# A change to a kernel

A Trainium2 kernel in raw Bass. Each change is traced through the code before it is run; then its result is given, and at the end why.

## The inputs

From the reference program:

~~~python
D_MODEL = 1024
BATCH = 1
SEQ = 1024
DEPTH = 1
HEAD_DIM = 64
Q_BLOCK = 128
EPS = 1e-6
A_HEADS = 8
A_W = A_HEADS * HEAD_DIM
B_HEADS = 8
B_W = B_HEADS * HEAD_DIM
B_Q_RANK = 256
B_KV_RANK = 128
IDX_HEADS = 8
IDX_DIM = 32
IDX_TOPK_MAX = 256
C_GROUPS = ((128, 1), (512, 4), (2048, 16))
C_HEADS_PER_GROUP = 4
C_HEADS = C_HEADS_PER_GROUP * len(C_GROUPS)
C_W = C_HEADS * HEAD_DIM
IN_WIDTHS = (A_W, A_W, A_W, A_HEADS, A_W,
             B_Q_RANK, B_KV_RANK, IDX_DIM, IDX_HEADS, B_W,
             C_W, C_W, C_W, C_W,
             D_MODEL, D_MODEL, D_MODEL)
D_IN = sum(IN_WIDTHS)
kernel_name = "hybrid_fox_dsa_dilated_gated"
F32 = jnp.float32
_drawn_inputs = setup_inputs
def setup_inputs(seed: int = 0) -> dict:
    key = jax.random.key(seed)
    ks = jax.random.split(key, 16)
    nrm = lambda k, shape, fan_in: jax.random.normal(k, shape, F32) * (fan_in ** -0.5)
    return {
        "x": jax.random.normal(ks[0], (BATCH, SEQ, D_MODEL), F32),
        "norm_g": 1.0 + 0.05 * jax.random.normal(ks[1], (DEPTH, D_MODEL), F32),
        "w_in": nrm(ks[2], (DEPTH, D_MODEL, D_IN), D_MODEL),
        "b_forget": 1.0 + 0.5 * jax.random.normal(ks[3], (DEPTH, A_HEADS), F32),
        "g_cq": 1.0 + 0.05 * jax.random.normal(ks[4], (DEPTH, B_Q_RANK), F32),
        "w_uq": nrm(ks[5], (DEPTH, B_Q_RANK, B_W), B_Q_RANK),
        "w_uq_idx": nrm(ks[6], (DEPTH, B_Q_RANK, IDX_HEADS * IDX_DIM), B_Q_RANK),
        "g_ckv": 1.0 + 0.05 * jax.random.normal(ks[7], (DEPTH, B_KV_RANK), F32),
        "w_ukv": nrm(ks[8], (DEPTH, B_KV_RANK, 2 * HEAD_DIM), B_KV_RANK),
        "w_a": nrm(ks[9], (DEPTH, A_W, D_MODEL), A_W),
        "w_b": nrm(ks[10], (DEPTH, B_W, D_MODEL), B_W),
        "w_c": nrm(ks[11], (DEPTH, C_W, D_MODEL), C_W),
        "w_o": nrm(ks[12], (DEPTH, D_MODEL, D_MODEL), D_MODEL),
        "final_g": 1.0 + 0.05 * jax.random.normal(ks[13], (D_MODEL,), F32),
    }
def setup_inputs(seed=0):
    import zlib
    import numpy as np
    out = dict(_drawn_inputs(seed))
    spreads = {}
    factors = {'g_ckv': 6.884}
    for name, (base, spread) in spreads.items():
        noise = np.random.default_rng([zlib.crc32(name.encode()), seed]).standard_normal(out[name].shape)
        drawn = base * np.exp(spread * noise) if base else spread * noise
        out[name] = __import__('jax').numpy.asarray(drawn.astype(out[name].dtype))
    for name, factor in factors.items():
        out[name] = (out[name] * factor).astype(out[name].dtype)
    return out
~~~

## The kernel

This version passes the check below. Parts that the changes do not touch are left out, as marked.

~~~python
from contextlib import ExitStack
import numpy as np
import concourse.bass as bass
from concourse import mybir
P = 128
D = 1024
T = 1024
KC = D // P
TB = T // P
HALF = 512
HD = 64
A_HEADS, B_HEADS, C_HEADS, IDX_HEADS = 8, 8, 12, 8
IDX_DIM = 32
TOPK = 256
PICKS = 6
BY_ACT = (4, 5)
EPS = 1e-6
SCALE = HD ** -0.5
C_GROUPS = ((128, 1), (512, 4), (2048, 16))
NEG = -1e30
CAUSAL = -1e38
WIDTHS = (("qa", 512), ("ka", 512), ("va", 512), ("fa", 8), ("za", 512), ("cq", 256), ("ckv", 128), ("kidx", 32),
          ("widx", 8), ("zb", 512), ("qc", 768), ("kc", 768), ("vc", 768), ("zc", 768), ("ga", D), ("gb", D), ("gc", D))
COL, at = {}, 0
# ... lines 25 to 29 left out
ALU = mybir.AluOpType
ACTF = mybir.ActivationFunctionType
RAW = 3
SPL = 3
EARLY = 1
RATE_B = 0.84
PTS = 4
RELUS = 3
IDX_BLOCKS = ((7,), (6,), (5,), (4,), (3, 2))
SHARES = 3
PW = 432
NCH = {"a": 4, "b": 4, "c": 6}
def c_slope(h):
    return float(np.float32(2.0 ** (-8.0 * (h + 1) / C_HEADS)))
def build_plan():
# ... lines 45 to 47 left out
    def use(b):
        uses[b] += 1
        return b, uses[b] - 1
    def ring():
        count["ring"] += 1
        return use(2 + count["ring"] % 2)
    def nxt(name, n=1):
        count[name] += n
        return count[name] - n
    def step(kind, **kw):
        plan.append((kind, kw))
        return kw
    later, defer = [], [False]
    def flush_later():
        while later:
            later.pop(0)()
    soon = []
    def flush_soon():
        while soon:
            soon.pop(0)()
    def split(br, c):
        for t in range(2):
            z = step("z_split", c=c, th=t, zn=count["z"] - 2 + t, hs=nxt("hs"), br=br)
            last_split[br, t] = z["hs"]
    def multiply(br, c, th):
        step("z_product", br=br, c=c, th=th, zn=nxt("z"), held=last_split.get((br, th)))
    def shared(br, c):
        for th in range(2):
            step("z_shared", br=br, c=c, th=th, zn=nxt("z"), held=last_split.get((br, th)))
        split(br, c)
    def tile_pieces(kind, c, src, chunks=KC, parts=1, **kw):
# ... lines 79 to 95 left out
        for base in range(0, chunks, 4):
# ... lines 97 to 112 left out
    def tile(*args, **kw):
        for _ in tile_pieces(*args, **kw):
            pass
    fill, owed = [], [0.0]
    def pump(pieces):
        waiting = len(soon)
        owed[0] += pieces
        while owed[0] >= 1 and fill:
            owed[0] -= 1
            flush_later()
            try:
                next(fill[0])
            except StopIteration:
                fill.pop(0)
                owed[0] += 1
                continue
            while waiting and soon:
                waiting -= 1
                soon.pop(0)()
        while waiting and soon:
            waiting -= 1
            soon.pop(0)()
        if not fill:
            owed[0] = 0.0
    def flush():
        while fill:
            pump(1)
        flush_later()
        flush_soon()
    picking = [("bit", n) for n in range(32)] + [("bound", 0), ("above", 0), ("above", 1), ("count", 0), ("equal", 0), ("equal", 1)]
    picking += [(kind, i) for i in range(2, TB) for kind in ("ties", "mask")]
    def pick():
        if picking:
            kind, n = picking.pop(0)
            step(kind, n=n)
    def pair_run(units, before, rate):
        n = len(units)
        defer[0] = True
        for s in range(n + 2):
            for f in before.get(s, []):
                f()
            def logits():
                x = units[s]
                x["slots"] = 2 if x["W"] > HALF else 1
                x.update(S=nxt("S", x["slots"]), L=nxt("L", 2), unit=nxt("unit"))
                units_seen.append(x)
                plan.append(("logits", x))
            def turn(x, groups):
                for g in x["groups"][groups]:
                    g.update(use=ring(), tp=nxt("tp"))
                    unit_of_tp.append(x)
                step("turn", unit=x, groups=groups)
            between = s < n and s >= 1 and units[s - 1]["W"] > HALF
            if s < n and not between:
                logits()
            if s >= 2:
                units[s - 2]["pv"] = ring()
                plan.append(("pv", units[s - 2]))
            if 1 <= s <= n:
                x = units[s - 1]
                parts = [(hh, c) for hh in range(2) for c in range(x["W"] // P)]
                x["groups"] = [dict(parts=parts[g0:g0 + 4]) for g0 in range(0, len(parts), 4)]
                if between:
                    turn(x, slice(0, 2))
                    logits()
                    turn(x, slice(2, None))
                else:
                    turn(x, slice(0, None))
            if s < n:
                plan.append(("exp", units[s]))
                if units[s]["br"] == "c" and s % 2 == 1:
                    pick()
            x = units[min(s, n - 1)]
            if s < n and x["br"] == "a" and x["ch"] == NCH["a"] - 1 and x["b"] in (5, 6):
                step("q_split", ch=0, half=x["b"] - 5)
            if s < n and x["br"] == "b" and x["ch"] and x["b"] == 2:
                step("q_split", ch=x["ch"], half=1)
            if s < n and x["br"] == "b" and x["ch"] + 1 < NCH["b"] and x["b"] == 6:
                step("q_split", ch=x["ch"] + 1, half=0)
            if x["br"] == "b" and s == 0:
                next(fill[0])
                owed[0] = 0.5
            elif x["br"] != "b" and s >= n:
                pump(1 if s == n else 0)
            elif x["br"] == "a" and x["ch"] == NCH["a"] - 1:
                pump(1 if x["b"] >= 3 else 0)
            elif x["br"] == "c" and x["ch"] in (0, NCH["c"] - 1):
                pump(1.25 if x["ch"] == 0 else 1.375)
            else:
                pump(2 * rate)
            flush_later()
        defer[0] = False
    def attend(br, after):
        units, before = [], {}
        for ch in range(NCH[br]):
            def next_fill(ch=ch):
                if br != "c" or ch:
                    flush()
                    fill.extend(qkv(br, ch + 1) if ch + 1 < NCH[br] else after())
            def v_turns(ch=ch):
                for half in range(2):
                    tiles["V" + br, ch, half] = ring()
                    step("v_turn", br=br, ch=ch, half=half, use=tiles["V" + br, ch, half])
            at = len(units)
            before.setdefault(at, []).append(next_fill)
            if br == "c" and ch == 0:
                before.setdefault(2, []).append(lambda: step("gates"))
                before.setdefault(4, []).append(lambda: step("gate_sums", u=[ring(), ring()]))
            before.setdefault(at + 1, []).append(v_turns)
            if br == "a":
                for h in range(2 * ch, 2 * ch + 2) if ch else ():
                    before.setdefault(at - 7 + 2 * (h % 2), []).append(lambda h=h: step("gate_row", h=h))
            for b in range(TB):
                W = {0: P * min(b + 1, 2), 1: P * (b % 2 + 1), 2: P}[ch // 2] if br == "c" else P * (b + 1)
                units.append(dict(br=br, ch=ch, b=b, W=W))
        pair_run(units, before, 0.8)
    def qkv(br, ch, parts=1):
        return [tile_pieces(w + br, ch, "h", parts=parts) for w in "qkv"]
    def share_turns(br):
        for half in range(2):
            step("share_turn", br=br, half=half, use=ring())
    def merge(br):
        n = NCH[br]
        early = EARLY if br == "a" else 0
        for c in range(early, n):
            for piece, _ in enumerate(tile_pieces("z" + br, c, "h", br=br)):
                if early and c == early + 2 and piece == 0:
                    later.append(lambda: soon.append(lambda: shared(br, 0)))
                    if not defer[0]:
                        flush_later()
                yield
        yield from tile_pieces("g" + br, 0, "h", br=br)
        for c in range(KC):
            ahead = {KC - 3: (KC - 2, KC - 1), KC - 2: (), KC - 1: ()} if br == "b" else {KC - 1: ()}
            for g in ahead.get(c, (c + 1,)):
                yield from tile_pieces("g" + br, g, "h", br=br)
            for th, _ in enumerate(tile_pieces("w" + br, c, "y", chunks=n, br=br, gate=tiles["g" + br, c])):
                if br == "b" and c >= KC - 3:
                    step("m_split", chunk=2 * (c - KC + 3) + th)
                yield
    step("phase", name="x")
    def x_pair(first, kp):
        step("x_turn", parts=[(2 * kp, first, 2), (2 * kp + 1, first, 2)], use=use(kp), hs=nxt("hs"))
    def x_turns(chunks):
        for kc in chunks:
            step("x_turn", parts=[(kc, TB // 2, 4)], use=use(kc % 4), hs=nxt("hs"))
    def turn_back(half, parts, free=None):
        for i, part in enumerate(parts):
            a = step("back", half=half, part=part, use=use(i % 4) if free else ring())
            if part < 3:
                a["hs"] = nxt("hs")
    def tokens(tb, chunks=range(KC)):
        step("tokens", tb=tb, chunks=chunks)
# ... lines 266 to 301 left out
    def project(kind, c, th):
        if kind == "b_q":
            step(kind, c=c, th=th, u=ring())
        else:
            step(kind, c=c, th=th, u=ring(), hs=nxt("hs"))
            low[kind, c] = count["hs"]
    pump(2)
    for th in range(2):
        project("i_q", 0, th)
    for h in range(2):
        step("i_stage", h=h, low=low["i_q", 0])
    pump(2)
    step("b_k", u=[ring(), ring()], hs=nxt("hs", 2))
    pump(2)
    step("b_v", u=[ring()])
    for h in range(IDX_HEADS):
        def end():
            if h in (1, 2):
                project("i_q", 1, h - 1)
            pump(1)
        beside = [lambda: project("b_q", h // 2, h % 2), lambda: None, lambda: pump(1), lambda: None, end]
        for k, (rows, other) in enumerate(zip(IDX_BLOCKS, beside)):
            step("i_dots", h=h, rows=rows, S=nxt("S"), n=h * len(IDX_BLOCKS) + k)
            other()
        if h + 2 < IDX_HEADS:
            step("i_stage", h=h + 2, low=low["i_q", (h + 2) // 4])
    step("phase", name="c")
    attend("c", lambda: qkv("a", 0) + [merge("c")])
    step("phase", name="c_stats")
    for g in range(3):
        for half in range(2):
            step("stat_turn", g=g, half=half, use=ring())
    pump(1)
    step("stat_back", use=ring())
    defer[0] = True
    pump(2)
    share_turns("c")
    next(fill[0])
    defer[0] = False
    step("phase", name="c_merge")
    flush_later()
    shares_done = False
    while fill:
        pump(1)
        a = next(a for kind, a in reversed(plan) if kind == "block")
        b = blocks[a["n"]]
        if b["kind"] == "wc" and not shares_done:
            shares_done = True
            for h in range(2):
                step("gate_row", h=h)
        if a["th"] == 0 and (b["kind"] == "gc" or b["base"] == 0 and (b["kind"] == "wc" or b["c"] in (2, 4))):
            pick()
    flush()
    assert not picking
    step("phase", name="a")
    attend("a", lambda: [tile_pieces("ea", c, "h") for c in range(EARLY)] + [merge("a")])
    step("phase", name="b")
    defer[0] = True
    next(fill[0])
    share_turns("a")
    pair_run([dict(br="b", ch=ch, b=b, W=(b + 1) * P) for ch in range(NCH["b"]) for b in range(TB)], {}, RATE_B)
    flush()
    step("phase", name="b_merge")
    fill.append(merge("b"))
    pump(2)
    share_turns("b")
    flush()
    step("phase", name="o")
    first_wo = len(blocks)
    for half in range(2):
        for cc in range(KC):
            blocks.append(dict(kind="wo", nk=4, c=cc, half=half))
    step("final", first=first_wo, uses=list(uses), S=count["S"])
    users = [a for kind, a in plan if kind in ("z_product", "z_shared")]
    for k, a in enumerate(users):
        a["k"] = k
        a["share"] = ("share", dict(br=a["br"], c=a["c"], th=a["th"], k=k, after=users[k - SHARES]["zn"] if k >= SHARES else None))
    ordered = []
    for kind, a in plan:
        ordered.append((kind, a))
        if kind == "share_turn" and a["half"]:
            ordered += [x["share"] for x in [x for x in users if x["br"] == a["br"]][:SHARES]]
        if kind in ("z_product", "z_shared") and a["k"] + SHARES < len(users) and users[a["k"] + SHARES]["br"] == a["br"]:
            ordered.append(users[a["k"] + SHARES]["share"])
    plan = ordered
    return plan, blocks, dict(unit_of_tp=unit_of_tp, units=units_seen, tiles=tiles, first_wo=first_wo)
def hybrid_layer_kernel(nc, x, norm_g, w_in, b_forget, g_cq, w_uq, w_uq_idx, g_ckv, w_ukv, w_a, w_b, w_c, w_o, final_g,
# ... lines 389 to 391 left out
    with ExitStack() as ctx:
        def sb(name, shape, dt=F32, es=ctx):
            return es.enter_context(nc.sbuf_tensor(name, shape, dt))
        def psum(name, cols):
            return ctx.enter_context(nc.psum_tensor(name, [P, cols], F32))
        def sem(name):
            return ctx.enter_context(nc.semaphore(name))
        hs = sb("hs", [P, 2, KC, T], F32R)
        def at(kib, name, shape, dt=F32):
            with ExitStack() as es:
                if kib:
                    sb(name + "_below", [P, int(kib * 256)], F32, es)
                return sb(name, shape, dt, es)
        xn, junk = at(0, "xn", [P, TB, D]), at(32, "junk", [P, 2, D])
        cq_hl, ckv_hl = at(0, "cq_hl", [P, 2, 2, T], F32R), at(16, "ckv_hl", [P, 2, T], F32R)
        ix_hl = at(52, "ix_hl", [P, 2, 2, IDX_HEADS * IDX_DIM], F32R)
        uq_hl = at(68, "uq_hl", [P, 2, 2, B_HEADS * HD], F32R)
        iq_hl = [at(56, "iq_hl0", [P, 2, T], F32R), at(76, "iq_hl1", [P, 2, T], F32R)]
        ukv_hl, kidx_hl = at(84, "ukv_hl", [P, 2, 3, HD], F32R), at(36, "kidx_hl", [P, T], F32R)
        pw_raw, pw_hl = at(40, "pw_raw", [P, KC, PW]), at(54, "pw_hl", [P, KC, 2, PW], F32R)
        low_nat, kidx_nat = at(40, "low_nat", [P, TB, 384]), at(86, "kidx_nat", [P, TB, P])
        moments, junk_t = at(82, "moments", [P, 4, TB, 2]), at(82.5, "junk_t", [P, 384])
        f_sum, f_log, f_bias = (at(k, f"f_{k}", [P, TB, A_HEADS]) for k in (84, 84.25, 84.5))
        f_raw, f_cum = at(72, "f_raw", [A_HEADS, T]), at(64, "f_cum", [A_HEADS, T])
        uq_raw, ix_raw = at(90, "uq_raw", [P, 2, B_HEADS * HD]), at(94, "ix_raw", [P, 2, IDX_HEADS * IDX_DIM])
        ukv_raw = at(96, "ukv_raw", [P, 2, HD])
        iq_st, relu_t = at(40, "iq_st", [P, 2, T], F32R), at(86, "relu_t", [P, RELUS, T])
        bq_raw = at(32, "bq_raw", [P, T])
        v_st = at(48, "v_st", [P, TB, HD])
        Y = {"c": at(0, "yc", [P, 6, T]), "a": at(0, "ya", [P, 4, T]), "b": at(64, "yb", [P, 4, T])}
        def hi_lo(kib, name):
            t = at(kib, name, [P, 2, T], F32R)
            return t[:, 0, :], t[:, 1, :]
        def by_turns(tiles, channels):
            return [tiles[ch % len(tiles)] for ch in range(channels)]
        k_c = [hi_lo(k, f"kc{k}") for k in (16, 88, 80)]
        Q = {"c": by_turns([hi_lo(k, f"qc{k}") for k in (24, 36)], NCH["c"]),
             "a": by_turns([hi_lo(k, f"qa{k}") for k in (80, 16)], NCH["a"])}
        K = {"c": [k_c[0], k_c[1], k_c[0], k_c[1], k_c[2],
                   (at(64, "kc_high", [P, T], F32R)[:], at(72, "kc_low", [P, T], F32R)[:])],
             "a": by_turns([hi_lo(k, f"ka{k}") for k in (88, 56)], NCH["a"])}
        V = {"c": [at(k, f"vc{k}", [P, TB, P]) for k in (32, 44)], "a": [at(k, f"va{k}", [P, TB, P]) for k in (68, 24)],
             "b": at(96, "vb", [P, TB, HD])}
        VT = {"c": at(48, "vtc", [P, T]), "a": at(72, "vta", [P, T])}
        PR = {"c": at(52, "pc", [P, 2, 2 * P]), "a": at(28, "pa", [P, 2, T]), "b": at(32, "pb", [P, 2, T])}
        PT = {"c": at(54, "ptc", [P, 4, 4, P]), "a": at(36, "pta", [P, 4, 4, P]), "b": at(40, "ptb", [P, 4, 4, P])}
# ... lines 438 to 448 left out
        YH = {"c": at(0, "ych", [P, 6, T], F32R), "a": at(0, "yah", [P, 4, T], F32R), "b": at(64, "ybh", [P, 4, T], F32R)}
        YL = {"c": at(24, "ycl", [P, 6, T], F32R), "a": at(16, "yal", [P, 4, T], F32R), "b": at(0, "ybl", [P, 4, T], F32R)}
# ... lines 451 to 480 left out
        bank = [psum(f"bank{i}", HALF) for i in range(4)]
# ... lines 482 to 484 left out
        qb_dram = nc.dram_tensor("qb_scratch", [B_HEADS // 2, P, T], F32, kind="Internal").ap()
        kb_dram = nc.dram_tensor("kb_scratch", [P, 2, T], F32R, kind="Internal").ap()
        vb_dram = nc.dram_tensor("vb_scratch", [P, TB, HD], F32, kind="Internal").ap()
        share_dram = {br: nc.dram_tensor(f"share_scratch_{br}", [C_HEADS, T], F32, kind="Internal").ap() for br in "cab"}
        cum_dram = nc.dram_tensor("cum_scratch", [A_HEADS, T], F32, kind="Internal").ap()
        m_dram = nc.dram_tensor("merged_scratch", [KC, P, T], F32, kind="Internal").ap()
# ... lines 491 to 508 left out
        cum_ready, kidx_high, kidx_low = sem("cum_ready"), sem("kidx_high"), sem("kidx_low")
        cum_stored, negc_in = sem("cum_stored"), [sem(f"negc_in{i}") for i in range(4)]
# ... lines 511 to 527 left out
        def full(eng, u):
            eng.wait_ge(bank_full[u[0]], u[1] + 1)
        def freed(eng, u):
            eng.wait_ge(bank_free[u[0]], u[1] + 1)
        def claim(pe, u):
            if u[1]:
                pe.wait_ge(bank_free[u[0]], u[1])
        def phase_end(eng, name, k):
            if name == "pool":
                eng.sem_inc(ended[name], 1)
            else:
                eng.drain().then_inc(ended[name], 1)
            if name != "pe":
                for other in ended:
                    if other != name:
                        eng.wait_ge(ended[other], k)
        def block_done(eng, n):
            if blocks[n]["last"]:
                full(eng, blocks[n]["done"])
            else:
                eng.wait_ge(w_used, sum(not b["last"] for b in blocks[:n + 1]))
# ... lines 549 to 552 left out
            def cols(w, col, width=P):
                return w[rows, col:col + width].rearrange("(k p) c -> p k c", p=P)
# ... lines 555 to 562 left out
        def by_residue(g, t, src, th):
            d = C_GROUPS[g][1]
            n = HALF // d
            return (t.rearrange("p (r x) -> p x r", r=d)[:, n * th:n * th + n, :],
                    src.rearrange("p (x r) -> p x r", r=d))
        def first_key(u):
            if u["br"] != "c":
                return 0
            if u["ch"] // 2 == 1:
                return u["b"] // 2 * 2 * P
            return (u["b"] + 1) * P - u["W"]
        def score_of(i):
            o = P * i * (i + 1) // 2
            return score[:, o:o + P * (i + 1)]
        def wo_of(half, cc):
            return wo_hl[half][:, (cc + KC // 2) % KC]
        def gate_of(br, c, th):
            if br == "b" and c == KC - 1:
                return last_gate[:, th * HALF:(th + 1) * HALF]
            return tm[:, 2 * (c % 2) + th, :]
        def logit_bias(u, hh):
            if u["br"] == "a":
                return negc[(2 * u["ch"] + hh) % 4][:, 0:u["W"]]
            if u["br"] == "b":
                return score_of(u["b"])
            return bmc[:, hh, 0:P] if u["ch"] // 2 == 2 else bmc[:, hh, 2 * P - u["W"]:2 * P]
        def stats_of(u, hh):
            if u["br"] == "c":
                h4 = 2 * (u["ch"] % 2) + hh
                return stat[:, u["ch"] // 2, u["b"], 0, h4:h4 + 1], stat[:, u["ch"] // 2, u["b"], 1, h4:h4 + 1]
            k, h = (u["L"] + hh) % 8, 2 * u["ch"] + hh
            return nmax[:, k:k + 1], den[:, u["b"], h:h + 1]
        def slot_of(u, hh):
            if u["slots"] == 2:
                return u["S"] + hh, slot[(u["S"] + hh) % 2][:, 0:u["W"]]
            return u["S"], slot[u["S"] % 2][:, hh * HALF:hh * HALF + u["W"]]
        def last_slot(u):
            return u["S"] + u["slots"] - 1
        steps = {}
        for kind, a in plan:
# ... lines 603 to 615 left out
        def turned_room(eng, grp):
            if grp["tp"] >= PTS:
                full(eng, info["unit_of_tp"][grp["tp"] - PTS]["pv"])
        def stat_rows(a):
            g, half = a["g"], a["half"]
            y, src = statT[:, g, :], bank[a["use"][0]][0:8, :]
            if g == 0:
                y = y[:, half * HALF:(half + 1) * HALF]
            elif g == 1:
                y = y.rearrange("q (x r) -> q r x", r=4)[:, 2 * half:2 * half + 2, :]
                src = src.rearrange("q (r x) -> q r x", r=2)
            else:
                y = y.rearrange("q (u c) -> q c u", c=16)[:, 8 * half:8 * half + 8, :]
                src = src.rearrange("q (c u) -> q c u", c=8)
            return y, src
# ... lines 631 to 664 left out
        def _(pool):
            g = nc.gpsimd
            chain = [0]
            def then(ins):
                chain[0] += 1
                ins.then_inc(pool_consts, 1)
                pool.wait_ge(pool_consts, chain[0])
# ... lines 672 to 691 left out
            def load_first_sums(branches):
                for c in range(2):
                    pool.wait_ge(m_stored[c], 16 * (KC // 2) * branches)
                    pool.dma_start(ms[:, c, :], m_dram[c]).then_inc(m_loaded[c], 16)
            def load_q(ch, half):
                src = qb_dram[ch][:, half * HALF:(half + 1) * HALF]
                pool.dma_start(qb[:, half, 1, :].bitcast(F32), src).then_inc(qb_in[half], 16)
            k = 0
            for kind, a in plan:
                if kind == "phase":
# ... lines 702 to 712 left out
                    if a["name"] == "c":
                        bias = b_forget[0].rearrange("(o h) -> o h", o=1).to_broadcast([P, A_HEADS])
                        pool.dma_start(f_bias[:, 0, :], bias).then_inc(bias_in, 16)
                        g.iota(srow[:], [[1, T]], base=P - T, channel_multiplier=-1,
                               allow_small_or_imprecise_dtypes=True).then_inc(pool_srow, 1)
                    if a["name"] == "b":
                        load_first_sums(1)
# ... lines 720 to 767 left out
                elif kind == "gate_sums":
                    pool.wait_ge(cum_ready, 1)
                    pool.dma_start(cum_dram, f_cum[:]).then_inc(cum_stored, 16)
                elif kind == "gate_row":
                    h = a["h"]
                    pool.wait_ge(cum_stored, 16)
                    if h == 1:
                        pool.wait_ge(z_mul, last_share_c + 1)
# ... lines 776 to 811 left out
        def _(pe):
            def split_product(out_, wh, wl, mh, ml, start, stop):
                pe.matmul(out_, wh, mh, start=start, stop=False)
                pe.matmul(out_, wh, ml, start=False, stop=False)
                return pe.matmul(out_, wl, mh, start=False, stop=stop)
            k = 0
            for kind, a in plan:
# ... lines 819 to 883 left out
                elif kind == "b_k":
                    pe.wait_ge(pw_low, 3)
                    for th, u in enumerate(a["u"]):
                        claim(pe, u)
                        ts = slice(th * HALF, (th + 1) * HALF)
                        split_product(bank[u[0]][:], ukv_hl[:, 0, 0:2, :], ukv_hl[:, 1, 0:2, :], ckv_hl[:, 0, ts],
                                      ckv_hl[:, 1, ts], True, True).then_inc(bank_full[u[0]], 1)
                elif kind == "b_v":
                    u = a["u"][0]
# ... lines 893 to 909 left out
                elif kind == "i_dots":
# ... lines 911 to 918 left out
                    for i in a["rows"]:
                        W = (i + 1) * P
# ... lines 921 to 939 left out
                            for u in tiles[w + br, a["ch"]]:
# ... lines 941 to 1042 left out
        def _(act):
            A = nc.scalar.activation
            chain = [0]
            done = [0]
            def then(ins):
                chain[0] += 1
                ins.then_inc(act_chain, 1)
                act.wait_ge(act_chain, chain[0])
            def split_high(upto):
                while done[0] < min(upto, len(blocks)):
# ... lines 1053 to 1059 left out
                    else:
                        if n >= SPL:
                            block_done(act, n - SPL)
                        dst, src = w_hl[:, n % SPL, 0, 0:b["nk"], :], w_raw[:, n % RAW, 0:b["nk"], :]
                    A(dst, src, ACTF.Copy).then_inc(w_high, 1)
            def split_nat(j):
                kk = slice(2 * j, 2 * j + 2)
                act.wait_ge(nat_in[j], 48)
                A(pw_hl[:, kk, 0, :], pw_raw[:, kk, :], ACTF.Copy).then_inc(nat_high, 1)
            k = counted = 0
            for kind, a in plan:
# ... lines 1071 to 1078 left out
                    def root(i):
                        act.wait_ge(var_ready, i + 1)
                        A(rstd[:, 1, i:i + 1], rstd[:, 0, i:i + 1], ACTF.Sqrt).then_inc(root_ready, 1)
# ... lines 1082 to 1113 left out
                elif kind == "back":
# ... lines 1115 to 1117 left out
                    if part < 3:
                        dst = ckv_hl[:, 0, ts] if part == 2 else cq_hl[:, 0, part, ts]
                        A(dst, bank[u[0]][:], ACTF.Copy, scale=gq[:, part:part + 1]).then_inc(high_ready, 1)
                    else:
                        A(kidx_hl[:, ts], bank[u[0]][:], ACTF.Copy).then_inc(kidx_high, 1)
                elif kind == "pw_split":
                    act.wait_ge(tok_full, TB)
                    act.wait_ge(pw_in, 48)
                    A(uq_hl[:, 0], uq_raw[:], ACTF.Copy)
                    A(ix_hl[:, 0], ix_raw[:], ACTF.Copy)
                    for r, s in ((0, 0), (1, 0), (2, 1)):
                        ins = A(ukv_hl[:, 0, r, :], ukv_raw[:, s, :], ACTF.Copy)
                    ins.then_inc(pw_high, 1)
                elif kind == "gates":
                    act.wait_ge(forget_sum, 1)
                    then(A(f_log[:], f_sum[:], ACTF.Abs))
                    then(A(f_log[:], f_log[:], ACTF.Exp, scale=-1.0))
                    A(f_log[:], f_log[:], ACTF.Ln, bias=1.0).then_inc(forget_log, 1)
                elif kind == "gate_sums":
                    for half, u in enumerate(a["u"]):
                        full(act, u)
                        A(f_raw[:, half * HALF:(half + 1) * HALF], bank[u[0]][0:A_HEADS, :], ACTF.Copy,
                          scale=-1.0).then_inc(bank_free[u[0]], 1)
                elif kind == "b_k":
                    for th, u in enumerate(a["u"]):
                        full(act, u)
                        A(iq_hl[1][:, 0, th * HALF:(th + 1) * HALF], bank[u[0]][:], ACTF.Copy).then_inc(high_ready, 1)
                elif kind == "b_v":
                    u = a["u"][0]
                    full(act, u)
                    A(v_st[:].rearrange("p b d -> p (b d)"), bank[u[0]][:], ACTF.Copy).then_inc(bank_free[u[0]], 1)
                elif kind == "q_split":
                    ch, half = a["ch"], a["half"]
                    act.wait_ge(qb_in[half], 16 * (ch + 1))
                    A(qb[:, half, 0, :], qb[:, half, 1, :].bitcast(F32), ACTF.Copy).then_inc(q_high, 1)
                elif kind in ("b_q", "i_q"):
                    c, th, u = a["c"], a["th"], a["u"]
# ... lines 1155 to 1164 left out
                    full(act, u)
                    A(dst[:, th * HALF:(th + 1) * HALF], bank[u[0]][:], ACTF.Copy, scale=scale).then_inc(done_sem, 1)
                elif kind == "i_dots":
                    act.wait_ge(slot_full, a["S"] + 1)
                    if a["n"] >= RELUS:
                        act.wait_ge(relu_used, a["n"] - RELUS + 1)
                    W = sum((i + 1) * P for i in a["rows"])
                    A(relu_t[:, a["n"] % RELUS, 0:W], slot[a["S"] % 2][:, 0:W], ACTF.Relu).then_inc(slot_free, 1)
                elif kind in ("qc", "qa", "kc", "ka", "vc", "va"):
                    br, what, th = kind[1], kind[0], a["th"]
                    if what == "v" and a["c"] and th == 0:
                        full(act, tiles["V" + br, a["c"] - 1, 1])
                    elif kind == "vc" and th == 0:
                        act.wait_ge(kv_spilled, 32)
                    elif what != "v" and a["c"] >= 2 and th == 0:
                        act.wait_ge(slot_full, last_S[br, a["c"] - 2] + 1)
                    elif br == "a" and a["c"] == 0 and th == 0:
                        act.wait_ge(slot_full, last_S["c", NCH["c"] - (1 if what == "v" else 2)] + 1)
                    if kind == "kc" and a["c"] == 5 and th == 0:
                        act.wait_ge(cum_stored, 16)
                    full(act, a["u"][th])
                    if kind == "ka" and a["c"] == 1 and th == 0:
                        for s in range(2):
                            act.wait_ge(m_stored[s], 16 * (KC // 2))
                    dst = {"q": Q, "k": K}[what][br][a["c"]][0] if what != "v" else VT[br][:]
                    d, src = dst[:, th * HALF:(th + 1) * HALF], bank[th][:]
                    if br == "c" and a["c"] // 2:
                        d, src = by_residue(a["c"] // 2, dst, src, th)
                    ins = A(d, src, ACTF.Copy, scale=SCALE if what == "q" else 1.0)
                    if what == "v":
                        ins.then_inc(bank_free[th], 1)
                    else:
                        ins.then_inc(qk_high, 1)
                elif kind == "v_turn":
# ... lines 1199 to 1202 left out
                    A(V[br][a["ch"] % 2][:, 4 * a["half"]:4 * a["half"] + 4, :].rearrange("p b c -> p (b c)"), bank[a["use"][0]][:],
                      ACTF.Copy).then_inc(bank_free[a["use"][0]], 1)
                elif kind == "logits":
                    if a["br"] == "c" and a["b"] == 0:
# ... lines 1207 to 1225 left out
                elif kind == "turn":
                    u = a["unit"]
                    for grp in u["groups"][a["groups"]]:
# ... lines 1229 to 1232 left out
                        A(PT[u["br"]][:, grp["tp"] % PTS, 0:n, :].rearrange("p c q -> p (c q)"), bank[b][:, 0:n * P],
                          ACTF.Copy).then_inc(bank_free[b], 1)
                elif kind == "pv":
                    br, ch, b = a["br"], a["ch"], a["b"]
# ... lines 1237 to 1243 left out
                    else:
                        y = y[:, b * P:(b + 1) * P]
                    A(y, src, ACTF.Copy).then_inc(bank_free[a["pv"][0]], 1)
                elif kind == "bit":
                    act.wait_ge(cand_ready, a["n"] + 1)
                    for j in BY_ACT:
                        W = P * (j + 3)
# ... lines 1251 to 1254 left out
                elif kind == "stat_turn":
                    if a["half"] == 0:
                        full(act, a["use"])
                        y, src = stat_rows(a)
                        A(y, src, ACTF.Copy).then_inc(bank_free[a["use"][0]], 1)
                elif kind == "stat_back":
                    full(act, a["use"])
                    A(natS[:].rearrange("p i g a h -> p (i g a h)"), bank[a["use"][0]][:, 0:TB * 24],
                      ACTF.Copy).then_inc(bank_free[a["use"][0]], 1)
                    act.wait_ge(share_diff, 1)
                    A(eS[:], eS[:], ACTF.Exp).then_inc(share_exp, 1)
                elif kind == "share_turn":
                    full(act, a["use"])
                    n = C_HEADS if a["br"] == "c" else A_HEADS
                    A(share_rows[a["br"]][0:n, a["half"] * HALF:(a["half"] + 1) * HALF], bank[a["use"][0]][0:n, :],
                      ACTF.Copy).then_inc(share_rows_full, 1)
                    act.wait_ge(share_rows_full, 2 * "cab".index(a["br"]) + a["half"] + 1)
                    act.sem_inc(bank_free[a["use"][0]], 1)
# ... lines 1273 to 1285 left out
                elif kind == "z_split":
                    th = a["th"]
                    act.wait_ge(z_mul, a["zn"] + 1)
                    A(YH[a["br"]][:, a["c"], th * HALF:(th + 1) * HALF], tm[:, 2 * th + 1, :], ACTF.Copy).then_inc(high_ready, 1)
                elif kind == "g":
                    br, c, th = a["br"], a["c"], a["th"]
# ... lines 1292 to 1299 left out
                elif kind == "m_split":
# ... lines 1301 to 1303 left out
                    act.wait_ge(mixed, mix_base["b"] + 2 * cc + 2)
                    A(hs[:, 0, cc, :], mT[:, cc, :], ACTF.Copy, scale=0.25).then_inc(m_high, 1)
                elif kind == "final":
                    for cc in range(KC):
                        if cc >= KC - 2:
                            A(hs[:, 0, cc, :], mT[:, cc, :], ACTF.Copy, scale=0.25).then_inc(m_high, 1)
                        split_high(a["first"] + cc + 1)
                    act.wait_ge(m_low, KC)
                    split_high(a["first"] + 2 * KC)
                    for b in range(TB):
# ... lines 1314 to 1319 left out
                        act.wait_ge(o_scale, b + 1)
                        A(xo[b][:, 0:HALF], xo[b][:, 0:HALF], ACTF.Copy, scale=rstd[:, 2, b:b + 1]).then_inc(out_first, 1)
        @block.vector
        def _(dve):
# ... lines 1324 to 1326 left out
            def then(ins):
                chain[0] += 1
                ins.then_inc(dve_chain, 1)
                dve.wait_ge(dve_chain, chain[0])
# ... lines 1331 to 1343 left out
            def next_bit(n):
                if n == 0:
                    dve.wait_ge(pool_causal, PICKS)
                    for j in range(PICKS):
                        W = P * (j + 3)
# ... lines 1349 to 1362 left out
            def count(j, op):
                W = P * (j + 3)
                return v.tensor_scalar(idle_out8[:, 0:W] if W <= 6 * P else idle_out[:, 0:W], score_of(j + 2),
                                       cand[:, j:j + 1].bitcast(F32), None, op, ALU.add, accum_out=val[:, j:j + 1])
            def low_of(dst, src, hi):
                v.tensor_tensor(dst, src, hi.bitcast(F32), ALU.subtract).then_inc(low_ready, 1)
            def m_split_low(cc):
                dve.wait_ge(m_high, cc + 1)
                v.scalar_tensor_tensor(hs[:, 1, cc, :], mT[:, cc, :], 0.25, hs[:, 0, cc, :].bitcast(F32), ALU.mult,
                                       ALU.subtract).then_inc(m_low, 1)
            k = 0
            for kind, a in plan:
# ... lines 1375 to 1382 left out
                elif kind == "x_norm":
                    def variance(i):
                        dve.wait_ge(ssq_ready, i + 1)
                        v.tensor_scalar(rstd[:, 0, i:i + 1], ssq[:, i:i + 1], 1.0 / D, EPS, ALU.mult, ALU.add).then_inc(
                            var_ready, 1)
                    first, last = a["blocks"]
# ... lines 1389 to 1405 left out
                elif kind == "token_norm":
# ... lines 1407 to 1409 left out
                    for r, width in enumerate((256, 128)):
                        v.tensor_scalar(moments[:, 1, tb, r:r + 1], moments[:, 0, tb, r:r + 1], 1.0 / width, EPS, ALU.mult,
                                        ALU.add).then_inc(rms_var, 1)
                    v.tensor_copy(kidx_nat[:, tb, :].rearrange("p (q d) -> p q d", q=4),
                                  src[:, 384:416].unsqueeze(1).to_broadcast([P, 4, IDX_DIM])).then_inc(tok_free, 1)
# ... lines 1415 to 1452 left out
                elif kind == "block":
                    if a["th"] == 0:
                        split_low(min(a["n"] + SPL, info["first_wo"] + KC // 2))
                elif kind == "gates":
                    dve.wait_ge(bias_in, 16)
                    v.tensor_tensor(f_sum[:], fnat, f_bias[:, 0:1, :].to_broadcast([P, TB, A_HEADS]), ALU.add).then_inc(
                        forget_sum, 1)
                    dve.wait_ge(forget_sum, 1)
                    dve.wait_ge(forget_log, 1)
                    v.scalar_tensor_tensor(fnat, f_sum[:], 0.0, f_log[:], ALU.min, ALU.subtract).then_inc(gates_ready, 1)
                elif kind == "gate_sums":
                    for u in a["u"]:
                        freed(dve, u)
                    v.tensor_tensor_scan(f_cum[:], f_raw[:], f_raw[:], 0.0, ALU.add, ALU.max).then_inc(cum_ready, 1)
                elif kind in ("qc", "kc", "qa", "ka"):
                    th, ts = a["th"], slice(a["th"] * HALF, (a["th"] + 1) * HALF)
                    high, low = (Q if kind[0] == "q" else K)[kind[1]][a["c"]]
                    to, was, src = low[:, ts], high[:, ts], bank[th][:]
                    if kind[1] == "c" and a["c"] // 2:
                        to, src = by_residue(a["c"] // 2, low, bank[th][:], th)
                        was, _ = by_residue(a["c"] // 2, high, bank[th][:], th)
                    dve.wait_ge(qk_high, a["n"] + 1)
                    v.scalar_tensor_tensor(to, src, SCALE if kind[0] == "q" else 1.0, was.bitcast(F32),
                                           ALU.mult, ALU.subtract).then_inc(bank_free[th], 1)
                elif kind == "b_k":
                    for th, u in enumerate(a["u"]):
# ... lines 1479 to 1577 left out
                        v.tensor_copy(y, src).then_inc(bank_free[a["use"][0]], 1)
# ... lines 1579 to 1601 left out
                elif kind == "z":
# ... lines 1603 to 1605 left out
                    dve.wait_ge(z_tanh, a["zt"] + 1)
                    v.scalar_tensor_tensor(z, z, 1.0, bank[th][:], ALU.add, ALU.mult).then_inc(bank_free[th], 1)
                    freed(dve, a["u"][th])
                elif kind == "z_product":
# ... lines 1610 to 1617 left out
                elif kind == "z_early":
                    c, th = a["c"], a["th"]
                    y, z = Y["a"][:, c, th * HALF:(th + 1) * HALF], tm_early[:, th, :]
                    dve.wait_ge(z_tanh, a["zt"] + 1)
                    v.scalar_tensor_tensor(z, z, 1.0, bank[th][:], ALU.add, ALU.mult).then_inc(bank_free[th], 1)
                    freed(dve, a["u"][th])
                    freed(dve, last_pv["a", c])
# ... lines 1625 to 1637 left out
                elif kind == "w":
# ... lines 1639 to 1643 left out
                    if br == "c":
                        if c >= 2:
                            dve.wait_ge(m_stored[c % 2], 16 * (c // 2))
                        v.scalar_tensor_tensor(so_far, gate, 1.0, bank[th][:], ALU.add, ALU.mult).then_inc(bank_free[th], 1)
                    else:
                        v.scalar_tensor_tensor(gate, gate, 1.0, bank[th][:], ALU.add, ALU.mult).then_inc(bank_free[th], 1)
                        freed(dve, a["u"][th])
                        dve.wait_ge(m_loaded[c % 2], 16 * ((KC // 2 if br == "b" else 0) + c // 2 + 1))
                        v.tensor_tensor(mT[:, c, ts] if br == "b" else so_far, so_far, gate, ALU.add).then_inc(mixed, 1)
                elif kind == "m_split":
                    m_split_low(a["chunk"])
                elif kind == "final":
# ... lines 1656 to 1661 left out
                    for b in range(TB):
                        dve.wait_ge(o_full, b + 1)
                        v.tensor_tensor(xo[b][:, 0:HALF], banks8[b], xo[b][:, 0:HALF], ALU.add).then_inc(o_free, 1)
                    dve.wait_ge(fg_in, 16)
                    for b in range(TB):
# ... lines 1667 to 1669 left out
                        dve.wait_ge(o_full, TB + b + 1)
                        v.tensor_tensor(xo[b][:, HALF:D], banks8[b], xo[b][:, HALF:D], ALU.add).then_inc(res_ready, 1)
                        dve.wait_ge(o_ssq, b + 1)
                        v.scalar_tensor_tensor(rstd[:, 0, b:b + 1], ssq[:, b:b + 1], 1.0 / D, nmax[:, b:b + 1], ALU.mult,
                                               ALU.add).then_inc(o_var, 1)
                        dve.wait_ge(o_root, b + 1)
                        v.reciprocal(rstd[:, 2, b:b + 1], rstd[:, 1, b:b + 1]).then_inc(o_scale, 1)
# ... lines 1677 to 1679 left out
_INS = ["x", "norm_g", "w_in", "b_forget", "g_cq", "w_uq", "w_uq_idx", "g_ckv", "w_ukv", "w_a", "w_b", "w_c", "w_o",
        "final_g"]
_OUTS = [((1, T, D), "float32")]
def kernel(**inputs):
# ... lines 1684 to 1689 left out
    for name in _INS:
        a = _np.ascontiguousarray(inputs[name])
        arrays[f"in_{name}_dram"] = a
        args.append(nc.dram_tensor(f"in_{name}_dram", a.shape, _mybir.dt.from_np(a.dtype), kind="ExternalInput").ap())
    for i, (shape, dtype) in enumerate(_OUTS):
        dt = _mybir.dt.from_np(_np.dtype(dtype))
        args.append(nc.dram_tensor(f"out_{i}_dram", shape, dt, kind="ExternalOutput").ap())
# ... lines 1697 to 1700 left out
~~~

## The check

Each version is built for the chip and then run in the instruction-level simulator with its race detector on. The run must end, and the outputs must be finite and agree with the reference within bounds. A version can fail by a data race, a semaphore race, a deadlock, NaN or inf, wrong values, a read of memory that it has not written, or a refusal by the build. The simulator fills memory that was never written with NaN and refuses most reads of bytes that still belong to an earlier tile.

## Change 1, to the kernel above

~~~diff
--- before.py
+++ after.py
@@ -215,9 +215,6 @@
                     step("v_turn", br=br, ch=ch, half=half, use=tiles["V" + br, ch, half])
             at = len(units)
             before.setdefault(at, []).append(next_fill)
-            if br == "c" and ch == 0:
-                before.setdefault(2, []).append(lambda: step("gates"))
-                before.setdefault(4, []).append(lambda: step("gate_sums", u=[ring(), ring()]))
             before.setdefault(at + 1, []).append(v_turns)
             if br == "a":
                 for h in range(2 * ch, 2 * ch + 2) if ch else ():
@@ -328,23 +325,29 @@
     step("phase", name="c")
     attend("c", lambda: qkv("a", 0) + [merge("c")])
     step("phase", name="c_stats")
+    defer[0] = True
     for g in range(3):
         for half in range(2):
             step("stat_turn", g=g, half=half, use=ring())
+        if g:
+            pump(1)
+    step("stat_back", use=ring())
     pump(1)
-    step("stat_back", use=ring())
-    defer[0] = True
-    pump(2)
+    step("phase", name="c_merge")
+    pump(1)
     share_turns("c")
-    next(fill[0])
     defer[0] = False
-    step("phase", name="c_merge")
     flush_later()
     shares_done = False
     while fill:
         pump(1)
         a = next(a for kind, a in reversed(plan) if kind == "block")
         b = blocks[a["n"]]
+        if b["kind"] == "zc" and b["c"] >= 3 and a["th"] == 0 and b["base"] == 0:
+            if b["c"] == 3:
+                step("gates")
+            if b["c"] == 5:
+                step("gate_sums", u=[ring(), ring()])
         if b["kind"] == "wc" and not shares_done:
             shares_done = True
             for h in range(2):
@@ -360,11 +363,10 @@
     next(fill[0])
     share_turns("a")
     pair_run([dict(br="b", ch=ch, b=b, W=(b + 1) * P) for ch in range(NCH["b"]) for b in range(TB)], {}, RATE_B)
+    share_turns("b")
     flush()
     step("phase", name="b_merge")
     fill.append(merge("b"))
-    pump(2)
-    share_turns("b")
     flush()
     step("phase", name="o")
     first_wo = len(blocks)
@@ -411,8 +413,8 @@
         pw_raw, pw_hl = at(40, "pw_raw", [P, KC, PW]), at(54, "pw_hl", [P, KC, 2, PW], F32R)
         low_nat, kidx_nat = at(40, "low_nat", [P, TB, 384]), at(86, "kidx_nat", [P, TB, P])
         moments, junk_t = at(82, "moments", [P, 4, TB, 2]), at(82.5, "junk_t", [P, 384])
-        f_sum, f_log, f_bias = (at(k, f"f_{k}", [P, TB, A_HEADS]) for k in (84, 84.25, 84.5))
-        f_raw, f_cum = at(72, "f_raw", [A_HEADS, T]), at(64, "f_cum", [A_HEADS, T])
+        f_sum, f_log, f_bias = (at(k, f"f_{k}", [P, TB, A_HEADS]) for k in (68, 68.25, 68.5))
+        f_cum = at(64, "f_cum", [A_HEADS, T])
         uq_raw, ix_raw = at(90, "uq_raw", [P, 2, B_HEADS * HD]), at(94, "ix_raw", [P, 2, IDX_HEADS * IDX_DIM])
         ukv_raw = at(96, "ukv_raw", [P, 2, HD])
         iq_st, relu_t = at(40, "iq_st", [P, 2, T], F32R), at(86, "relu_t", [P, RELUS, T])
@@ -1136,7 +1138,7 @@
                 elif kind == "gate_sums":
                     for half, u in enumerate(a["u"]):
                         full(act, u)
-                        A(f_raw[:, half * HALF:(half + 1) * HALF], bank[u[0]][0:A_HEADS, :], ACTF.Copy,
+                        A(f_cum[:, half * HALF:(half + 1) * HALF], bank[u[0]][0:A_HEADS, :], ACTF.Copy,
                           scale=-1.0).then_inc(bank_free[u[0]], 1)
                 elif kind == "b_k":
                     for th, u in enumerate(a["u"]):
@@ -1180,8 +1182,6 @@
                         act.wait_ge(slot_full, last_S[br, a["c"] - 2] + 1)
                     elif br == "a" and a["c"] == 0 and th == 0:
                         act.wait_ge(slot_full, last_S["c", NCH["c"] - (1 if what == "v" else 2)] + 1)
-                    if kind == "kc" and a["c"] == 5 and th == 0:
-                        act.wait_ge(cum_stored, 16)
                     full(act, a["u"][th])
                     if kind == "ka" and a["c"] == 1 and th == 0:
                         for s in range(2):
@@ -1463,7 +1463,7 @@
                 elif kind == "gate_sums":
                     for u in a["u"]:
                         freed(dve, u)
-                    v.tensor_tensor_scan(f_cum[:], f_raw[:], f_raw[:], 0.0, ALU.add, ALU.max).then_inc(cum_ready, 1)
+                    v.tensor_tensor_scan(f_cum[:], f_cum[:], f_cum[:], 0.0, ALU.add, ALU.max).then_inc(cum_ready, 1)
                 elif kind in ("qc", "kc", "qa", "ka"):
                     th, ts = a["th"], slice(a["th"] * HALF, (a["th"] + 1) * HALF)
                     high, low = (Q if kind[0] == "q" else K)[kind[1]][a["c"]]
~~~

### Trace

1. The diff, hunk by hunk.
   - `attend`: drops the `gates` step (entry 2) and the `gate_sums` step (entry 4) for branch c.
   - Plan, `c_stats`: `defer[0] = True` moves earlier, single pumps go between stat turns, and phase `c_merge` now starts before `share_turns("c")`. `next(fill[0])` goes.
   - Merge loop: emits `gates` at block zc 3 and `gate_sums` at zc 5 (two ring banks).
   - Phase b: `share_turns("b")` moves ahead of the flush and of phase `b_merge`.
   - Tiles: `f_sum`, `f_log`, `f_bias` go from 84 KiB to 68 KiB. `f_raw` (72 KiB) is deleted.
   - ACT `gate_sums` writes `f_cum`. The `kc` 5 wait on `cum_stored` goes. The DVE scan becomes in place.

2. Piece counts before the merge loop. A full tile has bases 0 and 4, and two `th`, taken as four pieces because the pick conditions count on it. The 50 picks test this: `picking` holds 32 + 6 + 12 = 50. Phase c calls `pick()` on odd s below 48, which is 24. The merge loop gives gc 8 × 2 = 16, wc 8, and zc 2 and zc 4, which is 2, so 26. 24 + 26 = 50, as `assert not picking` demands.

3. Does the reshuffle lose or gain a piece? In channel 5 of c the pumps are 8 × 1.375 = 11, plus 1 at s = n, so 12: exactly q, k, v of a. Before, `c_stats` took 1 + 2 + 1 = 4 pieces. Now it takes one after g = 1, one after g = 2, one after `stat_back`, and one after the phase, also 4. That is the whole of zc 0, so zc 2, 3, 4 and 5 all fall inside the loop and the pick total stays 50. The build assertion holds.

4. Do the new triggers fire once each? `owed` is an integer there, so each `pump(1)` adds one block. Base 0 with `th` 0 at c = 3 occurs once, and at c = 5 once. Both precede the first wc, where `gate_row` h = 0 and 1 are emitted. `gate_sums` is thus before `pool.wait_ge(cum_stored, 16)` on the pool queue.

5. Could a z product be planned before `share_turns("c")`, leaving DVE waiting on a share that is issued later? Piece 3 finishes `th` 0 of zc 0. With `defer` set, its z step waits in `later`. The pump after the phase runs `flush_later()`, planning z, then takes piece 4. That pump read `waiting = len(soon)` before its flush, with `soon` empty, so anything z queues stays there. `share_turns("c")` follows, and the queue drains only after it. No inversion. The queuing inside `tile_pieces` is left out, but the printed pump code itself drains none of this work before `share_turns("c")`.

6. Space at 64 KiB. `f_cum` takes [8, 1024] fp32, 64 to 68. The printed tenants are `kc_high` (64 to 68) and `yb` (64 to 80, branch b). `uq_hl` starts at 68. Is `kc_high` still being read when ACT writes `f_cum`? Its readers are the PE logits of channel 5. Two phase ends, `c_stats` and `c_merge`, lie between them, and ACT does `eng.wait_ge(ended[other], k)` on a PE drain. Closed.

7. The removed `cum_stored` wait on `kc` 5. It protected `f_cum` from being overwritten by K of channel 5 before its store. `f_cum` is now written after that channel, so the wait has nothing left to protect. Keeping it would have needed a store that comes later in the plan.

8. The 68 KiB tiles. Each is 8 × 8 × 4 = 256 bytes, at 68, 68.25 and 68.5. `f_bias` is filled by DMA at phase c and must live until zc 3. `uq_hl` (68 to 76) was read by PE before phase c, and the pool waits for PE's drained phase end. In phase c, `kc_high` stops at 68 and `kc_low` begins at 72. `va68` is written by `v_turn` of a, in phase a; `vta` at 72 is clear. The old spot at 84 lies under `qa80` (80 to 88), filled before the merge. DVE still has `dve.wait_ge(bias_in, 16)`.

9. ACT writing `f_cum` then DVE scanning it. Each half is copied with `.then_inc(bank_free[u[0]], 1)`, and DVE does `freed(dve, u)` for both. The Trainium skill (the PSUM page) says engine-attached updates fire on completion, so both halves have landed.

10. In-place scan. Output and both inputs are the same [8, 1024] fp32 pattern, same partitions, so no quadrant difference arises. Does a forward scan read an element after overwriting it? Element j is read by both inputs before result j is stored, and the VectorE page ties the split-port order that breaks overlapping operands to single-source operations. Two tensor inputs rule it out, so values match those with `f_raw`.

11. Store and reuse. Pool does `wait_ge(cum_ready, 1)`, stores, and `gate_row` waits for 16. Nothing printed rewrites 64 to 68 before branch b, long after. The two ring banks are claimed by PE through `claim` and released by ACT, the normal protocol.

12. What keeps `fnat` and the operand PE multiplies with alive until zc 5? Their placement is in left-out lines, as are statT, natS, `tm`, `ms` and the share rows. The printed code shows no conflict and no proof for these.

13. `share_turns("b")` before the flush. The plan puts the first three b shares after it, each waiting on an a user's `zn`. The a z steps come at the start of `merge("a")`, which has about 60 pieces; the b run pumps 33 × 1.68 ≈ 55 plus two direct `next` calls, so those are planned long before. No cycle.

14. Without the phase barrier, are `den` and the row buffer ordered? PE must have waited for the exp of every unit before transposing it, and ACT has executed `pv` of the last unit, waiting on its bank, before `share_turn`. ACT therefore follows PE's attention reads. Whether the DVE or PE part of `share_turn` has its own wait on the last exp is left out. The row store keeps its `share_rows_full` wait before freeing the bank, with values 5 and 6 for b.

15. Weighing: every printed hazard closes, and the plan counts agree. The riskiest new access is ACT's write of `f_cum` over `kc_high`, closed by `eng.wait_ge(ended[other], k)`. The remaining doubt lies in unseen tile placements and the b `share_turn` waits, where a race would show first. The forecast is that the version passes.

Verdict before the run: it passes the check (chance of passing: 70 in 100).

### Result

The version passed the check. It also gave the right result on a Trainium2 chip.

## Why change 1 passed

A near version deadlocked:

~~~text
DeadlockException: Deadlock detected!
simulate(): machine quiescent with 52 timeline(s) still parked — deadlock:
  core 0 I-10997: parked on SemWait { wait: SyncWait { sync_type: semaphore, id: 163, ant_name: Some("cum_stored"), wait_mode: sem_ge_imm, wait_value: Some(16), wait_reg: None }, receive_overhead_ns: 4 }
  core 0 I-14060: parked on SemWait { wait: SyncWait { sync_type: semaphore, id: 173, ant_name: Some("qk_high"), wait_mode: sem_ge_imm, wait_value: Some(23), wait_reg: None }, receive_overhead_ns: 7 }
[cut]
~~~

From that version to this one:

~~~diff
--- before.py
+++ after.py
@@ -1183,6 +1183,4 @@
                     elif br == "a" and a["c"] == 0 and th == 0:
                         act.wait_ge(slot_full, last_S["c", NCH["c"] - (1 if what == "v" else 2)] + 1)
-                    if kind == "kc" and a["c"] == 5 and th == 0:
-                        act.wait_ge(cum_stored, 16)
                     full(act, a["u"][th])
                     if kind == "ka" and a["c"] == 1 and th == 0:
~~~

The easiest break was the ACT wait that guarded `f_cum` against the write of `kc_high`. In the original, `gate_sums` was planned inside the c attention, before K of channel 5 overwrote `f_cum` at 64 KiB. `act.wait_ge(cum_stored, 16)` therefore waited on an earlier store. The change moves `gate_sums` into the merge, after that K tile.

The near version keeps the wait. ACT stops at `kc`, c = 5, th 0. The store needs `pool.wait_ge(cum_ready, 1)`. That needs DVE's scan, which needs both `freed(dve, u)`. Those are released by ACT's `gate_sums` copies, queued behind the wait. The message fits: the `cum_stored` >= 16 park names no engine, but the repair removes only ACT's wait on it, and the other printed one, Pool's in `gate_row`, stands behind Pool's `cum_ready` wait. `qk_high` >= 23 is likely DVE's: channels 0 to 4 give 20 increments, q of channel 5 gives 22, and the first half of its K is the 23rd.

With `gate_sums` moved, the overlap runs the other way: `f_cum` must not overwrite `kc_high` while PE reads it. The phase ends supply that order through `eng.wait_ge(ended[other], k)`, with PE's increment on a drain. `cum_ready` and `gate_row`'s own `cum_stored` wait still order the store. The deciding rule, no wait on an increment queued behind it, comes from the code and the message.

The trace in hindsight. The forecast was right, and step 7 decided it: it saw that keeping the wait would need a store planned later, which is the near version's deadlock. Step 6 closes the reverse overlap.

Step 6 is false in "The printed tenants are `kc_high` (64 to 68) and `yb`". `pw_hl` is 8 × 2 × 432 × 4 = 27648 bytes, 54 to 81 KiB, and `ybh` also starts at 64. Step 6 also misses a reader in "Its readers are the PE logits of channel 5": DVE reads `kc_high` as `was` when it forms the low half of that K. ACT waits for DVE's drained phase end as well, so none of these changes the finding.

The counts hold on recount: 50 picks, 4 pieces, 60 pieces of `merge("a")`, and 33 × 1.68 ≈ 55.

Step 5 assumed the piece order inside `tile_pieces`, which is left out; steps 12 and 14 left `fnat`, unseen placements and the b `share_turn` waits open. The checker's pass settles those for the simulator, and the chip gave the right result.

To carry over. When a producer step is moved later in a planned schedule, find every wait on its semaphore that now stands earlier on a queue the producer needs, and check that the memory overlap this wait guarded is ordered in the new direction.
